# A change to a kernel

A Trainium2 kernel in raw Bass. Each change is traced through the code before it is run; then its result is given, and at the end why.

## The inputs

From the reference program:

~~~python
D_MODEL = 1024
BATCH = 1
SEQ = 512
DEPTH = 2
DEC_BATCH = 8
DEC_SEQ = 8
PAST_LEN = 4096
PAGE_SIZE = 128
D_MIX = D_MODEL
LRU_WIDTH = D_MIX // 4
LRU_BLOCKS = 4
LRU_BLOCK_W = LRU_WIDTH // LRU_BLOCKS
LRU_CONV_W = 4
LRU_C = 8.0
SC_WIDTH = D_MIX // 4
SC_CONV_W = 3
MLA_HEADS = 8
QK_NOPE = 64
QK_ROPE = 32
V_HEAD = (D_MIX - LRU_WIDTH - SC_WIDTH) // MLA_HEADS
Q_LORA = 256
KV_LORA = 128
ROPE_THETA = 10000.0
Q_BLOCK = 128
SM_SCALE = (QK_NOPE + QK_ROPE) ** -0.5
N_IN = 2 * LRU_WIDTH + 3 * SC_WIDTH + Q_LORA + KV_LORA + QK_ROPE
N_GROUPS = 4
EXPERTS_PER_GROUP = 4
N_EXPERTS = N_GROUPS * EXPERTS_PER_GROUP
TOP_K = 2
D_FF_EXPERT = D_MODEL // 4
ALPHA = (2 * DEPTH) ** 0.25
BETA = (8 * DEPTH) ** -0.25
LN_EPS = 1e-5
RMS_EPS = 1e-6
kernel_name = "hymba_rglru_sconv_mla_hmoe_step"
~~~

The reference program's inputs, by name, type and shape:

~~~text
x_prompt: float32 [1, 512, 1024]
x_sample: float32 [8, 8, 1024]
cache_ckv: float32 [2, 320, 128, 128]
cache_krope: float32 [2, 320, 128, 32]
state_lru_h: float32 [2, 8, 256]
state_lru_conv: float32 [2, 8, 3, 256]
state_sconv: float32 [2, 8, 2, 256]
page_table: int32 [8, 32]
w_in: float32 [2, 1024, 1696]
lru_conv_w: float32 [2, 4, 256]
lru_conv_b: float32 [2, 256]
lru_gate_x_w: float32 [2, 4, 64, 64]
lru_gate_x_b: float32 [2, 256]
lru_gate_a_w: float32 [2, 4, 64, 64]
lru_gate_a_b: float32 [2, 256]
lru_lambda: float32 [2, 256]
sc_conv_w: float32 [2, 3, 256]
q_norm_g: float32 [2, 256]
kv_norm_g: float32 [2, 128]
w_uq: float32 [2, 256, 768]
w_uk: float32 [2, 128, 8, 64]
w_uv: float32 [2, 128, 8, 64]
w_out: float32 [2, 1024, 1024]
ln_mix_g: float32 [2, 1024]
ln_mix_b: float32 [2, 1024]
router_group_w: float32 [2, 1024, 4]
router_group_b: float32 [2, 4]
router_expert_w: float32 [2, 1024, 16]
router_expert_b: float32 [2, 16]
w_gate: float32 [2, 16, 1024, 256]
w_up: float32 [2, 16, 1024, 256]
w_down: float32 [2, 16, 256, 1024]
ln_ffn_g: float32 [2, 1024]
ln_ffn_b: float32 [2, 1024]
~~~

## The kernel

This version passes the check below. Parts that the changes do not touch are left out, as marked.

~~~python
from contextlib import ExitStack
import numpy as np
import concourse.bass as bass
from concourse import mybir
F32 = mybir.dt.float32
I32 = mybir.dt.int32
ALU = mybir.AluOpType
ACT = mybir.ActivationFunctionType
AX = mybir.AxisListType.X
P = 128
D = 1024
DEPTH = 2
SEQ = 512
NB = 8
NS = 8
NTOK = SEQ + NB * NS
TILES = 5
KC = D // P
W = 256
NH, NOPE, ROPE, VH = 8, 64, 32, 64
QK = NOPE + ROPE
QL, R = 256, 128
PAST, PAGE = 4096, 128
KEYS_ROW = 8
ROWS_PAGE = PAGE // KEYS_ROW
PAGES_CH = P // ROWS_PAGE
CHUNKS = PAST // PAGE // PAGES_CH
NE, FF = 16, 256
C = 128
SCALE = QK ** -0.5
# ... lines 31 to 33 left out
OVER = 2 * NTOK // (C + 1)
SLOTS = (NE + OVER) * C
# ... lines 36 to 50 left out
def cols(t):
    return slice(P * t, P * t + rows(t))
# ... lines 53 to 56 left out
class Own:
    def __init__(self, eng, sem, base=0):
        self.eng, self.sem, self.base, self.n = eng, sem, base, 0
    def __call__(self, ins):
        self.n += 1
        ins.then_inc(self.sem, 1)
    def settle(self):
        self.eng.wait_ge(self.sem, self.base + self.n)
    def link(self, ins):
        self(ins)
        self.settle()
def build(nc, a, o):
    ctx = ExitStack()
    with ctx:
# ... lines 71 to 73 left out
        for name in ["x_loaded", "table_loaded", "const_loaded", "xs_zeroed", "arena_clear", "zero_ready",
                     "idx_base", "layer_end", "layer_go"]:
            lasting[name] = ctx.enter_context(nc.semaphore(name))
        x_loaded, table_loaded, const_loaded = (lasting[n] for n in ["x_loaded", "table_loaded", "const_loaded"])
        xs_zeroed, arena_clear, zero_ready = (lasting[n] for n in ["xs_zeroed", "arena_clear", "zero_ready"])
        idx_base, layer_end, layer_go = (lasting[n] for n in ["idx_base", "layer_end", "layer_go"])
        ring_loaded = [ctx.enter_context(nc.semaphore(f"ring_loaded{i}")) for i in range(RING)]
        kv_loaded = [ctx.enter_context(nc.semaphore(f"kv_loaded{i}")) for i in range(2 * CHUNKS)]
# ... lines 82 to 84 left out
        def sem(name):
            s = ctx.enter_context(nc.semaphore(name))
# ... lines 87 to 93 stand in the diff
        xt_made, xt_act, xt_dve = sem("xt_made"), sem("xt_act"), sem("xt_dve")
        fm_made, fm_act, fm_dve = sem("fm_made"), sem("fm_act"), sem("fm_dve")
# ... lines 96 to 106 left out
        s_made, s_taken, nm_ready, p_ready = sem("s_made"), sem("s_taken"), sem("nm_ready"), sem("p_ready")
        pt_made, pt_taken, pv_made, o_ready, ot_made, ot_taken = (
            sem("pt_made"), sem("pt_taken"), sem("pv_made"), sem("o_ready"), sem("ot_made"), sem("ot_taken"))
# ... lines 110 to 112 left out
        lat_made, lat_act, lat_dve = sem("lat_made"), sem("lat_act"), sem("lat_dve")
        sc_made, sc_taken = sem("sc_made"), sem("sc_taken")
# ... lines 115 to 120 stand in the diff
        rt_made, lg_ready, re_ready, le_ready, ree_ready = (
            sem("rt_made"), sem("lg_ready"), sem("re_ready"), sem("le_ready"), sem("ree_ready"))
# ... lines 123 to 135 left out
        X = sb("X", [P, TILES, D])
        xt_mem = sb("xt_mem", [P, KC * NTOK])
        ring = sb("ring", [P, RING, SLAB])
        catT = sb("catT", [P, KC, NTOK])
        CKV = sb("CKV", [P, TILES, R])
# ... lines 141 to 152 left out
        zero = sb("zero", [P, 256])
        arena = sb("arena", [P, 17800])
        small = sb("small", [P, 64])
        idx_f = sb("idx_f", [P, NB * CHUNKS])
        idx_i = sb("idx_i", [P, NB * CHUNKS], I32)
        idx_1 = sb("idx_1", [P, 2 * CHUNKS], I32)
        w12 = sb("w12", [P, 2, TILES])
        slot_i = sb("slot_i", [P, 2, TILES], I32)
        over_i = sb("over_i", [1, 1 + OVER], I32)
        PS = ctx.enter_context(nc.psum_tensor("PS", [P, 8, 512], F32))
        xT = xt_mem[:, :].rearrange("p (c t) -> p c t", c=KC)
# ... lines 164 to 169 stand in the diff
        ident = const[:, C_ID:C_ID + P]
        tri = const[:, C_TRI:C_TRI + P]
        ones = const[:, C_ONE:C_ONE + P]
        mask = const[:, C_MASK:C_MASK + SEQ]
        mask_new = const[0:NB * NS, C_NEW:C_NEW + NB * NH * NS]
# ... lines 175 to 182 left out
        table = arena[:, 512:768].bitcast(I32)
        at = [0]
        def take(n):
            at[0] += n
            assert at[0] <= 17800, at[0]
            return arena[:, at[0] - n:at[0]]
        def v3(ap, k):
            return ap.rearrange("p (a b) -> p a b", a=k)
        PT = v3(take(TILES * 416), TILES)
# ... lines 192 to 194 left out
        KT = v3(take(NH * SEQ)[0:QK, :], NH)
        V = v3(take(4 * NH * VH), 4)
        lru_at = at[0]
        xa_pad, z_pad, XC, SI, SR, A, U = (v3(take(2 * LP), 2) for _ in range(7))
        ZC = U
        rope_tmp = v3(take(4 * 640), 4)
        junk = take(QL)
# ... lines 202 to 208 stand in the diff
        ropT = take(2 * 2 * P).rearrange("p (b k n) -> p b k n", b=2, k=2)
        QLb = take(NB * NH * NS).rearrange("p (b h s) -> p b h s", b=NB, h=NH)
# ... lines 211 to 217 stand in the diff
        XE = v3(take(2 * D), 2)
        XET = take(2 * D).rearrange("p (b k n) -> p b k n", b=2, k=KC)
        SG = v3(take(2 * 2 * C), 2)
        HT = take(2 * 2 * C).rearrange("p (b k n) -> p b k n", b=2, k=2)
        YE = v3(take(2 * D), 2)
        G = take(4 * D).rearrange("p (b k n) -> p b k n", b=2, k=2)
# ... lines 224 to 231 stand in the diff
        eps = sb("eps", [P, 2])
        HS = sb("HS", [P, 2, NB])
        xs = nc.dram_tensor("xs", (SLOTS, D), F32, kind="Internal").ap()
        ys = nc.dram_tensor("ys", (SLOTS, D), F32, kind="Internal").ap()
# ... lines 236 to 255 left out
        def _(sp):
            sp.dma_start(const[:, :], a["const"]).then_inc(const_loaded, 16)
            sp.dma_start(X[:, 0:4, :], a["x_prompt"].rearrange("a (t p) d -> p (a t) d", p=P)).then_inc(x_loaded, 16)
            sp.dma_start(X[0:64, 4, :], a["x_sample"].rearrange("b s d -> (b s) d")).then_inc(x_loaded, 16)
            def w_in_load(l, n):
# ... lines 261 to 271 stand in the diff
                def expert_load(e, slot, k):
                    src = lay(a[["w_gate", "w_up", "w_down"][k]], l)[bass.ds(e, 1)]
                    if k < 2:
                        src = src.rearrange("e (p c) f -> (e p) (c f)", c=KC)
# ... lines 276 to 284 left out
                    sp.wait_ge(fm_made, 6 + 2 * n)
                    w_out_load(n)
# ... lines 287 to 292 stand in the diff
                sp.dma_start(lay(o["ckv_s"], l).rearrange("b s r -> (b s) r"), CKV[0:64, 4, :]).then_inc(out_stored, 16)
                sp.dma_start(lay(o["kr_s"], l).rearrange("b s r -> (b s) r"), KR[0:64, 4, :]).then_inc(out_stored, 16)
                sp.wait_ge(kn_made, NH)
                sp.dma_start(ln_rows, lay(a["ln_mix"], l).partition_broadcast(P)).then_inc(ln_loaded, 16)
# ... lines 297 to 304 left out
                sp.sem_inc(states_stored, 1)
# ... lines 306 to 310 left out
                sp.dma_start(ln_rows, lay(a["ln_ffn"], l).partition_broadcast(P)).then_inc(ln_loaded, 16)
# ... lines 312 to 314 left out
                def ye_store(e, q):
                    sp.wait_ge(ye_act, e + 1)
                    sp.wait_ge(ye_dve, e + 1)
                    sp.sem_inc(sp_held, 1)
                    sp.dma_start(ys.rearrange("(e s) d -> e s d", s=C)[bass.ds(e, 1)].rearrange("e s d -> (e s) d"),
                                 YE[:, q, :]).then_inc(ye_stored[q], 16)
                def moe_step(e, q, load_x=True, load_gu=True, load_dn=True):
                    if load_x:
                        sp.wait_ge(xet_made, 2 * e + 2)
                        sp.sem_inc(sp_held, 1)
                        xe_load(e + 2, q)
                    if load_gu:
                        sp.wait_ge(gu_made, e + 1)
                        sp.sem_inc(sp_held, 1)
# ... lines 329 to 350 left out
                for q in range(2):
                    sp.wait_ge(ye_stored[q], 16 * NE // 2)
                n_over = sp.value_load(over_i[0:1, 0:1], min_val=0, max_val=OVER)
                with sp.If(n_over > 0):
                    with sp.Fori(0, n_over) as i:
# ... lines 356 to 365 left out
                        sp.sem_inc(sp_held, 1)
# ... lines 367 to 369 left out
                        sp.sem_inc(sp_held, 1)
                sp.sem_inc(ov_done, 1)
# ... lines 372 to 375 left out
                sp.sem_inc(layer_end, 1)
                sp.wait_ge(layer_go, l + 1)
                sp.sem_inc(sp_held, 1)
            sp.dma_start(o["y_p"].rearrange("a (t p) d -> p (a t) d", p=P), X[:, 0:4, :]).then_inc(x_loaded, 16)
            sp.dma_start(o["y_s"].rearrange("b s d -> (b s) d"), X[0:64, 4, :]).then_inc(x_loaded, 16)
# ... lines 381 to 390 stand in the diff
                pool.wait_ge(states_stored, 1)
                pool.memset(QRB, 0.0).then_inc(qrb_zero, 1)
                def gather(b, q, g):
                    s = CHUNKS * q + g
                    pool.tensor_copy(idx_1[:, s:s + 1], idx_i[:, bass.ds(b * CHUNKS + g, 1)]).then_inc(slot_idx, 1)
                    pool.wait_ge(slot_idx, b * CHUNKS + g + 1)
                    pool.sem_inc(pool_held, 1)
# ... lines 398 to 404 left out
                with pool.Fori(0, NB // 2 - 1) as i:
                    for q in range(2):
                        for g in range(CHUNKS):
                            pool.wait_ge(pvl_made, (2 * i + q) * CHUNKS + g + 1)
# ... lines 409 to 414 left out
                pool.wait_ge(xs_zeroed, 32)
# ... lines 416 to 434 left out
                pool.sem_inc(pool_held, 1)
                pool.drain()
                pool.sem_clear(layer_range)
                pool.sem_inc(layer_go, 1)
        @block.scalar
        def _(act):
            act.wait_ge(const_loaded, 16)
            with act.Fori(0, DEPTH) as l:
# ... lines 443 to 445 left out
                act.dma_start(kvg[:, :], lay(a["kvg"], l).partition_broadcast(P)).then_inc(kvg_loaded, 16)
# ... lines 447 to 451 left out
                act.dma_start(rbias[:, :], lay(a["rbias"], l).partition_broadcast(P)).then_inc(rout_loaded, 16)
# ... lines 453 to 458 left out
                for m in range(2, 8):
                    act.wait_ge(fm_made, m + 1)
                    j = m % 2
                    if m < 6:
                        f = ACT.Gelu_apprx_tanh if m < 4 else ACT.Copy
# ... lines 464 to 471 stand in the diff
                    act.wait_ge(tm_made, t + 1)
                    act.activation(PT[0:rows(t), t, :], PS[0:rows(t), 4 + t % 4, 0:416], ACT.Copy).then_inc(tm_taken, 1)
                act.wait_ge(par_loaded, 16)
                for g in range(2):
                    for j in range(2):
                        n = 2 * g + j
                        act.wait_ge(gate_made, n + 1)
                        dst, bias = (SI, SR)[g], par[:, j, P_GXB + g:P_GXB + g + 1]
                        act.activation(dst[:, j, 0:512], PS[:, n % 2, :], ACT.Sigmoid, bias=bias)
                        act.activation(dst[:, j, 512:600], PS[:, 2 + n % 2, 0:88], ACT.Sigmoid, bias=bias).then_inc(gate_taken, 1)
                act.wait_ge(ssq_ready, 1)
                act.activation(RST, SSQ, ACT.Sqrt, bias=eps[:, 0:1]).then_inc(rms_ready, 1)
                for t in range(TILES):
                    act.wait_ge(kt_made, t + 1)
                    for k in range(2):
                        ins = act.activation(cqT[:, k, cols(t)], PS[:, t % 2, P * k:P * k + rows(t)], ACT.Identity,
                                             scale=par[:, k, P_QG:P_QG + 1])
# ... lines 489 to 491 left out
                act.activation(lam_t[:, 0:2], lam_t[:, 0:2], ACT.Ln, bias=1.0).then_inc(lam_ln, 1)
                def qt_copy(t):
# ... lines 494 to 496 left out
                    act.activation(dst, src, ACT.Copy).then_inc(qt_act, 1)
# ... lines 498 to 507 left out
                for h in range(NH):
                    act.wait_ge(kn_made, h + 1)
                    act.activation(KT[0:NOPE, h, :], PS[0:NOPE, h % 2, :], ACT.Copy).then_inc(kn_taken, 1)
                act.wait_ge(loga_ready, 1)
                act.activation(A[:, :, 0:600], SR[:, :, 0:600], ACT.Exp)
                act.activation(U[:, :, 0:600], SR[:, :, 0:600], ACT.Tanh, scale=-1.0).then_inc(expa_ready, 1)
                act.wait_ge(mult2_ready, 1)
                act.activation(U[:, :, 0:600], SR[:, :, 0:600], ACT.Sqrt).then_inc(mult_ready, 1)
                act.wait_ge(st_made, 1)
# ... lines 517 to 530 stand in the diff
                ot_copy(3)
# ... lines 532 to 567 stand in the diff
                    for t in range(TILES):
                        r = rows(t)
                        act.wait_ge(var_ready, n * TILES + t + 1)
                        act.activation(BN[0:r, t % 2, 14:15], BN[0:r, t % 2, 13:14], ACT.Sqrt, bias=eps[0:r, 1:2]
# ... lines 572 to 575 left out
                act.activation(rt[:, 100:120], rt[:, 100:120], ACT.Exp).then_inc(re_ready, 1)
                act.wait_ge(le_ready, 1)
                act.activation(rt[:, 240:260], rt[:, 240:260], ACT.Exp).then_inc(ree_ready, 1)
                act.wait_ge(scattered, l * (16 * 2 * TILES) + 16 * 2 * TILES)
                act.activation(X[:, 0:4, :], X[:, 0:4, :], ACT.Copy, scale=ALPHA)
                act.activation(X[0:64, 4, :], X[0:64, 4, :], ACT.Copy, scale=ALPHA).then_inc(ax_ready, 1)
                def xet_copy(e, q):
                    act.wait_ge(xet_made, 2 * e + 1)
                    act.activation(XET[:, q, 0:4, :], v3(PS[:, 0, :], 4), ACT.Copy).then_inc(xet_act, 1)
                def silu(e, q):
                    act.wait_ge(gu_made, e + 1)
                    act.activation(SG[:, q, :], PS[:, 2 + q, 0:2 * C], ACT.Silu).then_inc(silu_ready, 1)
                def ye_copy(e, q, wait_store):
# ... lines 589 to 591 left out
                    act.activation(YE[:, q, 0:512], PS[:, 4 + 2 * q, :], ACT.Copy).then_inc(ye_act, 1)
# ... lines 593 to 610 left out
                with act.If(n_over > 0):
                    with act.Fori(0, n_over) as i:
                        act.wait_ge(ov_pe, 3 * i + 1)
                        act.activation(XET[:, 0, 0:4, :], v3(PS[:, 0, :], 4), ACT.Copy).then_inc(ov_act, 1)
                        act.wait_ge(ov_pe, 3 * i + 2)
                        act.activation(SG[:, 0, :], PS[:, 2, 0:2 * C], ACT.Silu).then_inc(ov_act, 1)
                        act.wait_ge(ov_pe, 3 * i + 3)
                        act.wait_ge(ye_stored[0], 16 * NE // 2)
                        act.activation(YE[:, 0, 0:512], PS[:, 4, :], ACT.Copy).then_inc(ov_act, 1)
                stds(1)
                act.drain()
                act.sem_inc(layer_end, 1)
# ... lines 623 to 628 stand in the diff
            dve.wait_ge(const_loaded, 16)
            dve.wait_ge(table_loaded, 16)
            dve.wait_ge(arena_clear, 1)
            pages = v3(arena[:, 0:256], NB * CHUNKS)
            dve.tensor_tensor(pages, v3(table, NB * CHUNKS), sel.unsqueeze(1).to_broadcast([P, NB * CHUNKS, PAGES_CH]),
                              ALU.mult).then_inc(idx_base, 1)
            dve.wait_ge(idx_base, 4)
            dve.tensor_reduce(idx_f[:, :], pages, AX, ALU.add).then_inc(idx_base, 1)
            dve.wait_ge(idx_base, 5)
            dve.tensor_scalar(idx_f[:, :], idx_f[:, :], float(ROWS_PAGE), p16, ALU.mult, ALU.add).then_inc(idx_base, 1)
            dve.wait_ge(idx_base, 6)
            layer_rows = float(a["cache"].shape[0] // DEPTH)
            with dve.Fori(0, DEPTH) as l:
# ... lines 642 to 659 left out
                for j in range(2):
                    dve.wait_ge(fm_made, j + 1)
                    dve.tensor_copy(xa_pad[:, j, 3:3 + SEQ], PS[:, j, :])
                    dve.tensor_copy(seg_a(xa_pad, j, 3, NS), v3(PS[:, 2 + j, 0:64], NB)).then_inc(fm_dve, 1)
# ... lines 664 to 693 left out
                for t in range(TILES):
                    r = rows(t)
                    dve.wait_ge(tm_taken, t + 1)
                    for k, (lo, n) in enumerate([(0, QL), (QL, R)]):
                        own.link(dve.tensor_tensor_reduce(out=junk[0:r, 0:n], in0=PT[0:r, t, lo:lo + n], in1=PT[0:r, t, lo:lo + n],
                                                          scale=1.0 / n, scalar=0.0, op0=ALU.mult, op1=ALU.add,
                                                          accum_out=SSQ[0:r, 2 * t + k:2 * t + k + 1]))
# ... lines 701 to 751 left out
                dve.tensor_copy(KT[NOPE:QK, :, :], KRT[:, 0:SEQ].unsqueeze(1).to_broadcast([ROPE, NH, SEQ])).then_inc(kr_ready, 1)
# ... lines 753 to 758 left out
                dve.sem_inc(loga_ready, 1)
# ... lines 760 to 765 left out
                for t in range(4):
                    dve.wait_ge(v_made, t + 1)
                    dve.tensor_copy(V[:, t, :], PS[:, 4 + t, :]).then_inc(v_taken, 1)
                dve.wait_ge(mult_ready, 1)
                own.link(dve.tensor_tensor(SI[:, :, 0:600], SI[:, :, 0:600], U[:, :, 0:600], ALU.mult))
                for j in range(2):
# ... lines 772 to 783 left out
                    own(dve.tensor_copy(v3(ST[:, j, ST_S + 2:NST], NB), seg_z(z_pad, j, NS, 2)))
                own.settle()
                dve.sem_inc(st_ready, 1)
                dve.wait_ge(st_made, 1)
                def pt_copy(i):
                    n = i // NH + 1
# ... lines 790 to 814 stand in the diff
                        o_scale(qb - 1)
# ... lines 816 to 824 left out
                                    QTs[NOPE:QK, :, :].rearrange("p h (b s) -> p b h s", b=NB)).then_inc(qrb_ready, 1)
# ... lines 826 to 848 stand in the diff
                        dve.tensor_tensor(s, s, mb.unsqueeze(1).to_broadcast([P, KEYS_ROW, 64]), ALU.subtract).then_inc(sub_ready, 1)
                    dve.tensor_tensor(PNs[0:64, :], SN[:, bass.ds(b * 64, 64)], mb[0:64, :], ALU.subtract).then_inc(sub_ready, 1)
                def back_4(b, q):
                    dve.wait_ge(exp_ready, b * (CHUNKS + 1) + CHUNKS)
# ... lines 853 to 862 stand in the diff
                    if back:
                        back_2(b - 1, 1 - q)
                    lat_copy(b, 2)
                    if back:
                        back_3(b - 1, 1 - q)
# ... lines 868 to 875 stand in the diff
                    step(2 * i + 2, 0)
# ... lines 877 to 882 stand in the diff
                    r, v, bn = rows(t), VV[0:rows(t), t % 2, :], BN[0:rows(t), t % 2, :]
# ... lines 884 to 887 left out
                    own.link(dve.reciprocal(bn[:, 15:16], bn[:, 14:15]))
# ... lines 889 to 891 left out
                for t in range(TILES):
# ... lines 893 to 895 left out
                    dve.scalar_tensor_tensor(out=VV[0:r, t % 2, :], in0=X[0:r, t, :], scalar=ALPHA,
                                             in1=PS[0:r, b:b + 2, :].rearrange("p a b -> p (a b)"),
                                             op0=ALU.mult, op1=ALU.add).then_inc(y_taken, 1)
# ... lines 899 to 1042 left out
        def _(pe):
            pe.wait_ge(const_loaded, 16)
            pe.wait_ge(x_loaded, 32)
            with pe.Fori(0, DEPTH) as l:
# ... lines 1047 to 1134 left out
                for h in range(NH):
                    if h >= 2:
                        pe.wait_ge(kn_taken, h - 1)
                    pe.matmul(PS[0:NOPE, h % 2, :], w_uk[:, NOPE * h:NOPE * h + NOPE], CKT[:, 0:SEQ], start=True, stop=True).then_inc(kn_made, 1)
                pe.wait_ge(uv_loaded, 16)
                pe.wait_ge(q_taken, TILES)
                for t in range(4):
                    pe.matmul(PS[:, 4 + t, :], CKT[:, cols(t)], w_uv[:, :], start=True, stop=True).then_inc(v_made, 1)
                pe.wait_ge(st_ready, 1)
                pe.wait_ge(qt_act, TILES)
                for j in range(2):
                    ins = pe.transpose(PS[0:NST, 2, P * j:P * j + P], ST[:, j, :], ident)
# ... lines 1147 to 1162 stand in the diff
                    if h == 0 and qb >= 2:
# ... lines 1164 to 1178 stand in the diff
                pe.wait_ge(v_taken, 4)
# ... lines 1180 to 1188 stand in the diff
                    if i % NH == 3 and i > NH:
                        turn_o(i // NH - 1)
# ... lines 1191 to 1196 left out
                pe.wait_ge(ot_taken, 4)
                pe.wait_ge(qrb_ready, 4)
                pe.wait_ge(ql_taken, 1)
                pe.matmul(PS[0:64, 7, :], CKT[:, SEQ:NTOK], QLb.rearrange("p b h s -> p (b h s)"), start=True, stop=False)
                pe.matmul(PS[0:64, 7, :], KRT[:, SEQ:NTOK], QRB[0:ROPE, :, 0, :], start=False, stop=True).then_inc(sn_made, 1)
# ... lines 1202 to 1221 stand in the diff
                    n = b * CHUNKS + g
                    pe.wait_ge(lat_act, 2 * n + 2)
                    pe.wait_ge(lat_dve, n + 1)
                    if not (isinstance(b, int) and b == 0 and g < 2):
                        pe.wait_ge(sc_taken, n - 1)
                    bank = PS[:, 5 + g % 2, :]
                    qr = QRB[:, bass.ds(b, 1), :, :].rearrange("p b k c -> p (b k c)")
                    ql = QLb[:, bass.ds(b, 1), :, :].rearrange("p b h s -> p (b h s)")
                    for h in range(2):
                        pe.matmul(bank[:, 256 * h:256 * h + 256], ropT[:, g % 2, h, :], qr, start=True, stop=True)
                        for k in range(4 * h, 4 * h + 4):
                            ins = pe.matmul(bank[:, 64 * k:64 * k + 64], latT[:, g % 2, k, :], ql, start=False, stop=True,
                                            skip_group_check=True)
                    ins.then_inc(sc_made, 1)
# ... lines 1236 to 1259 stand in the diff
                    score_kv(b, q, 0)
# ... lines 1261 to 1273 stand in the diff
                        weigh_kv(b - 1, 1 - q, 2)
                        weigh_kv(b - 1, 1 - q, 3)
                        weigh_new(b - 1, 1 - q)
                pe.wait_ge(sn_taken, 1)
                step(0, 0, back=False)
# ... lines 1279 to 1283 left out
                spread_max(NB - 1)
                for g in range(CHUNKS):
# ... lines 1286 to 1291 stand in the diff
                pe.wait_ge(yc_act, 1)
                pe.wait_ge(yc_dve, 1)
# ... lines 1294 to 1410 left out
    both = np.concatenate([np.cos(ang), np.sin(ang)], 1).reshape(TILES, P, 32)
# ... lines 1412 to 1469 left out
~~~

## The check

Each version is built for the chip and then run in the instruction-level simulator with its race detector on. The run must end, and the outputs must be finite and agree with the reference within bounds. A version can fail by a data race, a semaphore race, a deadlock, NaN or inf, wrong values, a read of memory that it has not written, or a refusal by the build. The simulator fills memory that was never written with NaN and refuses most reads of bytes that still belong to an earlier tile. The race detector takes semaphore waits and drains, with what follows from them, as order. Queue order serves between TensorE's matmuls and transposes, except in the row-tile case below; on another engine it does not order a compute instruction's write after an earlier compute instruction's read, whatever the distance. It also counts as data races, when nothing orders them, two engines on one PSUM bank and 32-partition quadrant, reads included; two matmuls from different row tiles of one tiling mode into one bank and quadrant; and two Pool instructions in which different Q7 cores both read or both write the same 16 partitions, the cores being counted from each operand's start partition. A wait on an engine's compute instruction covers its earlier compute instructions. Most reads of SBUF or PSUM bytes last written under another tensor's name are refused, padding included.

## Change 1, to the kernel above

~~~diff
--- before.py
+++ after.py
@@ -87,7 +87,7 @@
             per_layer.append(s)
             return s
         dve_own, act_own = sem("dve_own"), sem("act_own")
-        dve_back = sem("dve_back")
+        dve_back, dve_max = sem("dve_back"), sem("dve_max")
         pe_held, pool_held, sp_held = sem("pe_held"), sem("pool_held"), sem("sp_held")
         par_loaded, uq_loaded, uk_loaded, uv_loaded = sem("par_loaded"), sem("uq_loaded"), sem("uk_loaded"), sem("uv_loaded")
         gatew_loaded, rout_loaded, kvg_loaded, ln_loaded = sem("gatew_loaded"), sem("rout_loaded"), sem("kvg_loaded"), sem("ln_loaded")
@@ -115,6 +115,7 @@
         m1_ready, mt_made, md_ready, mb_made = sem("m1_ready"), sem("mt_made"), sem("md_ready"), sem("mb_made")
         sub_ready, exp_ready, ps_ready = sem("sub_ready"), sem("exp_ready"), sem("ps_ready")
         pvl_made, sum_made, ol_taken = sem("pvl_made"), sem("sum_made"), sem("ol_taken")
+        olt_made, olt_taken = sem("olt_made"), sem("olt_taken")
         yc_made, yc_act, yc_dve = sem("yc_made"), sem("yc_act"), sem("yc_dve")
         y_made, y_taken = sem("y_made"), sem("y_taken")
         var_ready, std_ready, g_ready, x_ready = sem("var_ready"), sem("std_ready"), sem("g_ready"), sem("x_ready")
@@ -164,6 +165,7 @@
         QTp = xt_mem[0:QK, 0:NH * SEQ].rearrange("p (h t) -> p h t", h=NH)
         QTs = xt_mem[0:QK, NH * SEQ:KC * NTOK].rearrange("p (h t) -> p h t", h=NH)
         S_sb = xt_mem[:, 0:2 * CHUNKS * 512].rearrange("p (b g c) -> p b g c", b=2, g=CHUNKS)
+        OL = xt_mem[:, NH * SEQ:KC * NTOK]
         w_uq = wq_mem[:, 0:2 * 768].rearrange("p (k n) -> p k n", k=2)
         w_uk = wq_mem[:, 2 * 768:2 * D]
         ln_rows = wq_mem[:, :].rearrange("p (a n) -> p a n", a=2)
@@ -202,7 +204,8 @@
         ST = v3(take(2 * NST), 2)
         ST2 = take(2 * P)[0:NST, :]
         at[0] = lru_at
-        S2, P2, PT2 = (v3(take(2 * 512), 2) for _ in range(3))
+        S2 = v3(take(3 * 512), 3)
+        P2, PT2 = (v3(take(2 * 512), 2) for _ in range(2))
         O2 = v3(take(2 * 512), 2)
         at[0] = 0
         latT = take(2 * KEYS_ROW * P).rearrange("p (b k n) -> p b k n", b=2, k=KEYS_ROW)
@@ -211,7 +214,7 @@
         QRB = take(NB * 4 * 64).rearrange("p (b k c) -> p b k c", b=NB, k=4)
         SN = take(NB * 64)[0:64, :]
         OLT = take(NH * 64).rearrange("p (h t) -> p h t", h=NH)
-        M1, MD, PS1, PN, RS, PNs, MB = (take(n) for n in (2 * 64, P, 2 * 64, 2 * 64, 64, 64, 64))
+        M1, MD, PS1, PN, M2, PNs, MB = (take(n) for n in (2 * 64, P, 2 * 64, 2 * 64, 2 * 64, 64, 64))
         KV = take(2 * CHUNKS * KEYS_ROW * (R + ROPE)).rearrange("p (s n) -> p s n", s=2 * CHUNKS)
         at[0] = 0
         VV = v3(take(2 * D), 2)
@@ -224,8 +227,8 @@
         rt = take(1200)
         SSQ, RST = small[:, 0:10], small[:, 10:20]
         sp8, lam_t = small[:, 20:22], small[:, 22:26]
-        MX, NM = small[:, 26:28], small[:, 28:30]
-        MC = small[0:64, 30:31]
+        MX, NM = small[:, 26:29], small[:, 29:32]
+        MC, RS = small[0:64, 32:33], small[0:64, 33:34]
         BN = sb("BN", [P, 2, 16])
         LSUM = sb("LSUM", [P, 4, NH])
         RL = sb("RL", [P, 4, NH])
@@ -261,11 +264,6 @@
                 sp.dma_start(slab(n % RING), lay(a["w_in"], l)[:, n, :]).then_inc(ring_loaded[n % RING], 16)
             for n in range(RING):
                 w_in_load(0, n)
-            sp.wait_ge(zero_ready, 1)
-            sp.dma_start(xs.rearrange("(p k) (j n) -> p (k j) n", p=P, n=256),
-                         zero[:, :].unsqueeze(1).to_broadcast([P, SLOTS // P * 4, 256])).then_inc(xs_zeroed, 16)
-            sp.dma_start(ys[NE * C:SLOTS, :].rearrange("(p k) (j n) -> p (k j) n", p=P, n=256),
-                         zero[:, :].unsqueeze(1).to_broadcast([P, OVER * C // P * 4, 256])).then_inc(xs_zeroed, 16)
             with sp.Fori(0, DEPTH) as l:
                 def w_out_load(n):
                     sp.dma_start(slab(2 + n), lay(a["w_out"], l)[:, n, :]).then_inc(ring_loaded[2 + n], 16)
@@ -287,6 +285,12 @@
                 sp.wait_ge(tm_made, TILES)
                 w_out_load(3)
                 expert_load(0, 0, 0)
+                with sp.If(l < 1):
+                    sp.wait_ge(zero_ready, 1)
+                    sp.dma_start(xs.rearrange("(p k) (j n) -> p (k j) n", p=P, n=256),
+                                 zero[:, :].unsqueeze(1).to_broadcast([P, SLOTS // P * 4, 256])).then_inc(xs_zeroed, 16)
+                    sp.dma_start(ys[NE * C:SLOTS, :].rearrange("(p k) (j n) -> p (k j) n", p=P, n=256),
+                                 zero[:, :].unsqueeze(1).to_broadcast([P, OVER * C // P * 4, 256])).then_inc(xs_zeroed, 16)
                 sp.wait_ge(norm_ready, TILES + 1)
                 sp.dma_start(lay(o["ckv_p"], l).rearrange("b (t p) r -> p (b t) r", p=P), CKV[:, 0:4, :]).then_inc(out_stored, 16)
                 sp.dma_start(lay(o["kr_p"], l).rearrange("b (t p) r -> p (b t) r", p=P), KR[:, 0:4, :]).then_inc(out_stored, 16)
@@ -381,10 +385,8 @@
             sp.wait_ge(x_loaded, 64)
         @block.gpsimd
         def _(pool):
+            pool.dma_start(table, a["page_table"].partition_broadcast(P)).then_inc(table_loaded, 16)
             pool.memset(zero[:, :], 0.0).then_inc(zero_ready, 1)
-            pool.memset(arena[:, :], 0.0).then_inc(arena_clear, 1)
-            pool.wait_ge(arena_clear, 1)
-            pool.dma_start(table, a["page_table"].partition_broadcast(P)).then_inc(table_loaded, 16)
             with pool.Fori(0, DEPTH) as l:
                 pool.wait_ge(ot_taken, 4)
                 pool.wait_ge(pt_made, 4 * NH)
@@ -464,8 +466,6 @@
                         act.activation(catT[:, m - 2, 0:SEQ], PS[:, m % 2, :], f)
                         act.activation(catT[:, m - 2, SEQ:NTOK], PS[:, 2 + m % 2, 0:64], f).then_inc(fm_act, 1)
                     else:
-                        if m == 6:
-                            act.wait_ge(arena_clear, 1)
                         act.activation(z_pad[:, j, 2:2 + SEQ], PS[:, m % 2, :], ACT.Copy)
                         act.activation(seg_z(z_pad, j, 2, NS), v3(PS[:, 2 + m % 2, 0:64], NB), ACT.Copy).then_inc(fm_act, 1)
                 for t in range(TILES):
@@ -517,14 +517,14 @@
                 act.activation(ST2, PS[0:NST, 2, 0:2 * P], ACT.Copy).then_inc(st_taken, 1)
                 def ot_copy(qb):
                     act.wait_ge(ot_made, qb + 1)
-                    act.activation(catT[:, 4:8, P * qb:P * qb + P], v3(PS[:, 6 + qb % 2, :], 4), ACT.Copy).then_inc(ot_taken, 1)
+                    act.activation(catT[:, 4:8, P * qb:P * qb + P], v3(PS[:, 7, :], 4), ACT.Copy).then_inc(ot_taken, 1)
                 for i in range(4 * NH):
                     qb, h = i // NH, i % NH
                     nk = P * (qb + 1)
                     act.wait_ge(nm_ready, i + 1)
                     if i >= 2:
                         act.wait_ge(pt_made, i - 1)
-                    act.activation(P2[:, i % 2, 0:nk], S2[:, i % 2, 0:nk], ACT.Exp, bias=NM[:, i % 2:i % 2 + 1], scale=SCALE,
+                    act.activation(P2[:, i % 2, 0:nk], S2[:, i % 3, 0:nk], ACT.Exp, bias=NM[:, i % 3:i % 3 + 1], scale=SCALE,
                                    accum_out=LSUM[:, qb, h:h + 1]).then_inc(p_ready, 1)
                     if h == 3 and qb > 0:
                         ot_copy(qb - 1)
@@ -532,36 +532,38 @@
                 def lat_copy(b, g):
                     n = b * CHUNKS + g
                     act.wait_ge(lat_made, n * 3 + 1)
+                    act.activation(ropT[:, g % 2, :, :], v3(PS[:, 4, 0:256], 2), ACT.Copy).then_inc(lat_act, 1)
+                    act.wait_ge(lat_made, n * 3 + 2)
                     act.activation(latT[:, g % 2, 0:4, :], v3(PS[:, 2 * (g % 2), :], 4), ACT.Copy).then_inc(lat_act, 1)
-                    act.wait_ge(lat_made, n * 3 + 3)
-                    act.activation(ropT[:, g % 2, :, :], v3(PS[:, 4, 0:256], 2), ACT.Copy
-                                   ).then_inc(lat_act, 1)
                 def sc_copy(b, q, g):
                     act.wait_ge(sc_made, b * CHUNKS + g + 1)
                     act.activation(S_sb[:, q, g, :], PS[:, 5 + g % 2, :], ACT.Copy).then_inc(sc_taken, 1)
-                def exps(b, q):
-                    for g in range(CHUNKS):
+                def exps(b, q, *chunks):
+                    for g in chunks:
                         act.wait_ge(sub_ready, b * (CHUNKS + 1) + g + 1)
-                        act.activation(S_sb[:, q, g, :], S_sb[:, q, g, :], ACT.Exp, scale=SCALE).then_inc(exp_ready, 1)
-                    act.wait_ge(sub_ready, b * (CHUNKS + 1) + CHUNKS + 1)
-                    act.activation(PN[0:64, 64 * q:64 * q + 64], PNs[0:64, :], ACT.Exp, scale=SCALE).then_inc(exp_ready, 1)
+                        if g < CHUNKS:
+                            act.activation(S_sb[:, q, g, :], S_sb[:, q, g, :], ACT.Exp, scale=SCALE).then_inc(exp_ready, 1)
+                        else:
+                            act.activation(PN[0:64, 64 * q:64 * q + 64], PNs[0:64, :], ACT.Exp, scale=SCALE).then_inc(exp_ready, 1)
                 def step(b, q, back=True):
                     lat_copy(b, 0)
                     lat_copy(b, 1)
                     sc_copy(b, q, 0)
                     lat_copy(b, 2)
+                    if back:
+                        exps(b - 1, 1 - q, 0, 1)
                     sc_copy(b, q, 1)
                     lat_copy(b, 3)
+                    if back:
+                        exps(b - 1, 1 - q, 2, 3, 4)
                     sc_copy(b, q, 2)
-                    if back:
-                        exps(b - 1, 1 - q)
                     sc_copy(b, q, 3)
                 step(0, 0, back=False)
                 with act.Fori(0, NB // 2 - 1) as i:
                     step(2 * i + 1, 1)
                     step(2 * i + 2, 0)
                 step(NB - 1, 1)
-                exps(NB - 1, 1)
+                exps(NB - 1, 1, 0, 1, 2, 3, 4)
                 act.wait_ge(yc_made, 1)
                 act.activation(catT[0:64, 4:8, SEQ:NTOK], v3(PS[0:64, 0, 0:256], 4), ACT.Copy).then_inc(yc_act, 1)
                 def stds(n):
@@ -623,6 +625,7 @@
                 act.wait_ge(layer_go, l + 1)
         @block.vector
         def _(dve):
+            dve.memset(PT[64:P, 4, :], 0.0).then_inc(arena_clear, 1)
             dve.memset(eps[:, 0:1], RMS_EPS).then_inc(idx_base, 1)
             dve.memset(eps[:, 1:2], LN_EPS).then_inc(idx_base, 1)
             dve.memset(small[:, :], 1.0).then_inc(idx_base, 1)
@@ -790,25 +793,25 @@
                     dve.wait_ge(pt_made, i + 1)
                     if i >= 2:
                         dve.wait_ge(pv_made, i - 1)
-                    dve.tensor_copy(PT2[:, i % 2, 0:P * n], PS[:, 2 + i % 2, 0:P * n]).then_inc(pt_taken, 1)
+                    dve.tensor_copy(PT2[:, i % 2, 0:P * n], PS[:, 3 + i % 2, 0:P * n]).then_inc(pt_taken, 1)
                 def o_scale(qb):
                     dve.wait_ge(pv_made, NH * (qb + 1))
                     if qb >= 2:
                         dve.wait_ge(ot_made, qb - 1)
                     own.link(dve.reciprocal(RL[:, qb, :], LSUM[:, qb, :]))
-                    dve.tensor_tensor(v3(O2[:, qb % 2, :], NH), v3(PS[:, 4 + qb % 2, :], NH),
+                    dve.tensor_tensor(v3(O2[:, qb % 2, :], NH), v3(PS[:, 5 + qb % 2, :], NH),
                                       RL[:, qb, :].unsqueeze(2).to_broadcast([P, NH, VH]), ALU.mult).then_inc(o_ready, 1)
                 for i in range(4 * NH):
                     qb, h = i // NH, i % NH
                     nk = P * (qb + 1)
                     dve.wait_ge(s_made, i + 1)
-                    if i >= 2:
-                        dve.wait_ge(p_ready, i - 1)
-                    dve.tensor_tensor_reduce(out=S2[:, i % 2, 0:nk], in0=PS[:, i % 2, 0:nk], in1=mask[:, SEQ - nk:SEQ], scale=1.0,
-                                             scalar=-3e38, op0=ALU.add, op1=ALU.max, accum_out=MX[:, i % 2:i % 2 + 1]
+                    if i >= 3:
+                        dve.wait_ge(p_ready, i - 2)
+                    dve.tensor_tensor_reduce(out=S2[:, i % 3, 0:nk], in0=PS[:, i % 3, 0:nk], in1=mask[:, SEQ - nk:SEQ], scale=1.0,
+                                             scalar=-3e38, op0=ALU.add, op1=ALU.max, accum_out=MX[:, i % 3:i % 3 + 1]
                                              ).then_inc(s_taken, 1)
                     dve.wait_ge(s_taken, i + 1)
-                    dve.tensor_scalar(NM[:, i % 2:i % 2 + 1], MX[:, i % 2:i % 2 + 1], -SCALE, None, ALU.mult).then_inc(nm_ready, 1)
+                    dve.tensor_scalar(NM[:, i % 3:i % 3 + 1], MX[:, i % 3:i % 3 + 1], -SCALE, None, ALU.mult).then_inc(nm_ready, 1)
                     if i >= 1:
                         pt_copy(i - 1)
                     if h == 2 and qb > 0:
@@ -826,23 +829,29 @@
                 dve.wait_ge(sn_made, 1)
                 dve.tensor_tensor(SN, PS[0:64, 7, :], mask_new, ALU.add).then_inc(sn_taken, 1)
                 def lat_copy(b, g):
-                    dve.wait_ge(lat_made, (b * CHUNKS + g) * 3 + 2)
+                    dve.wait_ge(lat_made, (b * CHUNKS + g) * 3 + 3)
                     dve.tensor_copy(latT[:, g % 2, 4:8, :], v3(PS[:, 2 * (g % 2) + 1, :], 4)).then_inc(lat_dve, 1)
                 def back_1(b, q):
                     dve.wait_ge(sc_taken, b * CHUNKS + CHUNKS)
-                    chain = Own(dve, dve_back, b * 4)
-                    m1 = M1[:, 64 * q:64 * q + 64]
-                    chain.link(dve.tensor_reduce(m1, S_sb[:, q, :, :].rearrange("p g (k c) -> p c g k", c=64), mybir.AxisListType.XY, ALU.max))
+                    chain = Own(dve, dve_max, b * 3 + 1)
+                    m1, m2 = M1[:, 64 * q:64 * q + 64], M2[:, 64 * q:64 * q + 64]
+                    chain.link(dve.tensor_reduce(m1, S_sb[:, q, 3, :].rearrange("p (k c) -> p c k", c=64), AX, ALU.max))
+                    chain.link(dve.tensor_tensor(m1, m1, m2, ALU.max))
                     dve.tensor_tensor(m1[0:64, :], m1[0:64, :], SN[:, bass.ds(b * 64, 64)], ALU.max).then_inc(m1_ready, 1)
+                def back_0(b, q):
+                    dve.wait_ge(sc_taken, b * CHUNKS + CHUNKS - 1)
+                    chain = Own(dve, dve_max, b * 3)
+                    chain.link(dve.tensor_reduce(M2[:, 64 * q:64 * q + 64], S_sb[:, q, 0:3, :].rearrange("p g (k c) -> p c g k", c=64),
+                                                 mybir.AxisListType.XY, ALU.max))
                 def back_2(b, q):
-                    chain = Own(dve, dve_back, b * 4 + 1)
+                    chain = Own(dve, dve_back, b * 3)
                     dve.wait_ge(mt_made, b + 1)
-                    chain.link(dve.tensor_reduce(MC, PS[0:64, 7, 128:256], AX, ALU.max))
+                    chain.link(dve.tensor_reduce(MC, PS[0:64, 7, 256:384], AX, ALU.max))
                     dve.tensor_scalar(MD[0:64, :], ones[0:64, :], MC, None, ALU.mult).then_inc(md_ready, 1)
                 def back_3(b, q):
                     dve.wait_ge(mb_made, b + 1)
-                    chain = Own(dve, dve_back, b * 4 + 2)
-                    chain.link(dve.tensor_copy(MB, PS[:, 7, 256:320]))
+                    chain = Own(dve, dve_back, b * 3 + 1)
+                    chain.link(dve.tensor_copy(MB, PS[:, 7, 384:448]))
                     mb = MB
                     for g in range(CHUNKS):
                         s = v3(S_sb[:, q, g, :], KEYS_ROW)
@@ -853,10 +862,12 @@
                     dve.tensor_reduce(PS1[:, 64 * q:64 * q + 64], S_sb[:, q, :, :].rearrange("p g (k c) -> p c g k", c=64),
                                       mybir.AxisListType.XY, ALU.add).then_inc(ps_ready, 1)
                 def back_5(b, q):
-                    chain = Own(dve, dve_back, b * 4 + 3)
+                    chain = Own(dve, dve_back, b * 3 + 2)
                     dve.wait_ge(sum_made, b + 1)
-                    chain.link(dve.reciprocal(RS, PS[:, 7, 64:128]))
-                    dve.tensor_tensor(OLT[:, :, bass.ds(b * NS, NS)], v3(PS[:, 7, 0:64], NH), v3(RS, NH), ALU.mult).then_inc(ol_taken, 1)
+                    chain.link(dve.reciprocal(RS, PS[0:64, 7, 128:129]))
+                    dve.tensor_scalar(OL[64 * q:64 * q + 64, bass.ds((b // 2) * R, R)] if isinstance(b, int) else
+                                      OL[64 * q:64 * q + 64, bass.ds(b * (R // 2) - q * (R // 2), R)],
+                                      PS[0:64, 7, 0:R], RS, None, ALU.mult).then_inc(ol_taken, 1)
                 def step(b, q, back=True):
                     lat_copy(b, 0)
                     lat_copy(b, 1)
@@ -868,8 +879,10 @@
                     lat_copy(b, 3)
                     if back:
                         back_4(b - 1, 1 - q)
+                    back_0(b, q)
+                    back_1(b, q)
+                    if back:
                         back_5(b - 1, 1 - q)
-                    back_1(b, q)
                 step(0, 0, back=False)
                 with dve.Fori(0, NB // 2 - 1) as i:
                     step(2 * i + 1, 1)
@@ -877,6 +890,11 @@
                 step(NB - 1, 1)
                 for back in [back_2, back_3, back_4, back_5]:
                     back(NB - 1, 1)
+                dve.wait_ge(olt_made, 1)
+                for q in range(2):
+                    dve.tensor_copy(OLT.rearrange("p h (j q s) -> p j q h s", j=NB // 2, q=2)[:, :, q],
+                                    PS[:, 2, :].rearrange("p (j q h s) -> p j q h s", j=NB // 2, q=2, h=NH)[:, :, q]
+                                    ).then_inc(olt_taken, 1)
                 dve.wait_ge(yc_made, 1)
                 dve.tensor_copy(catT[64:P, 4:8, SEQ:NTOK], v3(PS[0:64, 1, 0:256], 4)).then_inc(yc_dve, 1)
                 def norm(n, t):
@@ -1147,16 +1165,16 @@
                 ins.then_inc(st_made, 1)
                 def scores(i):
                     qb, h = i // NH, i % NH
-                    if i >= 2:
-                        pe.wait_ge(s_taken, i - 1)
-                    pe.matmul(PS[:, i % 2, 0:P * (qb + 1)], QTp[:, h, cols(qb)], KT[:, h, 0:P * (qb + 1)], start=True, stop=True
+                    if i >= 3:
+                        pe.wait_ge(s_taken, i - 2)
+                    pe.matmul(PS[:, i % 3, 0:P * (qb + 1)], QTp[:, h, cols(qb)], KT[:, h, 0:P * (qb + 1)], start=True, stop=True
                               ).then_inc(s_made, 1)
                 def turn_p(i):
                     pe.wait_ge(p_ready, i + 1)
                     if i >= 2:
                         pe.wait_ge(pt_taken, i - 1)
                     for j in range(i // NH + 1):
-                        ins = pe.transpose(PS[:, 2 + i % 2, P * j:P * j + P], P2[:, i % 2, P * j:P * j + P], ident)
+                        ins = pe.transpose(PS[:, 3 + i % 2, P * j:P * j + P], P2[:, i % 2, P * j:P * j + P], ident)
                     ins.then_inc(pt_made, 1)
                 def weigh(i):
                     qb, h = i // NH, i % NH
@@ -1164,15 +1182,15 @@
                         pe.wait_ge(o_ready, qb - 1)
                     pe.wait_ge(pt_taken, i + 1)
                     for j in range(qb + 1):
-                        ins = pe.matmul(PS[:, 4 + qb % 2, VH * h:VH * h + VH], PT2[:, i % 2, P * j:P * j + P], V[:, j, VH * h:VH * h + VH],
+                        ins = pe.matmul(PS[:, 5 + qb % 2, VH * h:VH * h + VH], PT2[:, i % 2, P * j:P * j + P], V[:, j, VH * h:VH * h + VH],
                                         start=(j == 0), stop=(j == qb))
                     ins.then_inc(pv_made, 1)
                 def turn_o(qb):
                     pe.wait_ge(o_ready, qb + 1)
-                    if qb >= 2:
-                        pe.wait_ge(ot_taken, qb - 1)
+                    if qb >= 1:
+                        pe.wait_ge(ot_taken, qb)
                     for j in range(4):
-                        ins = pe.transpose(PS[:, 6 + qb % 2, P * j:P * j + P], O2[:, qb % 2, P * j:P * j + P], ident)
+                        ins = pe.transpose(PS[:, 7, P * j:P * j + P], O2[:, qb % 2, P * j:P * j + P], ident)
                     ins.then_inc(ot_made, 1)
                 pe.wait_ge(kn_taken, NH)
                 pe.wait_ge(kr_ready, 1)
@@ -1180,9 +1198,10 @@
                 pe.wait_ge(st_taken, 1)
                 pe.wait_ge(qt_dve, TILES)
                 scores(0)
+                scores(1)
                 for i in range(4 * NH):
-                    if i + 1 < 4 * NH:
-                        scores(i + 1)
+                    if i + 2 < 4 * NH:
+                        scores(i + 2)
                     turn_p(i)
                     if i >= 1:
                         weigh(i - 1)
@@ -1202,20 +1221,21 @@
                 def turn_kv(b, q, g):
                     n, s = b * CHUNKS + g, CHUNKS * q + g
                     pe.wait_ge(kv_loaded[s], l * (16 * NB // 2) + kv_count(b, q))
-                    if not (isinstance(b, int) and b == 0 and g < 2):
+                    first = isinstance(b, int) and b == 0
+                    lat = KV[:, s, 0:KEYS_ROW * R]
+                    rop = KV[:, s, KEYS_ROW * R:]
+                    if not (first and g == 0):
+                        pe.wait_ge(lat_act, 2 * n - 1)
+                    for k in range(2):
+                        ins = pe.transpose(PS[:, 4, P * k:P * k + P], rop[:, P * k:P * k + P], ident)
+                    ins.then_inc(lat_made, 1)
+                    if not (first and g < 2):
                         pe.wait_ge(lat_act, 2 * n - 2)
                         pe.wait_ge(lat_dve, n - 1)
-                    lat = KV[:, s, 0:KEYS_ROW * R]
-                    rop = KV[:, s, KEYS_ROW * R:]
                     for h in range(2):
                         for k in range(4):
                             ins = pe.transpose(PS[:, 2 * (g % 2) + h, P * k:P * k + P], lat[:, P * (4 * h + k):P * (4 * h + k) + P], ident)
                         ins.then_inc(lat_made, 1)
-                    if not (isinstance(b, int) and b == 0 and g == 0):
-                        pe.wait_ge(lat_act, 2 * n)
-                    for k in range(2):
-                        ins = pe.transpose(PS[:, 4, P * k:P * k + P], rop[:, P * k:P * k + P], ident)
-                    ins.then_inc(lat_made, 1)
                 def kv_count(b, q):
                     return 16 * (b // 2 + 1) if isinstance(b, int) else b * 8 + (16 - 8 * q)
                 def score_kv(b, q, g):
@@ -1236,24 +1256,25 @@
                 def turn_max(b, q):
                     pe.wait_ge(m1_ready, b + 1)
                     pe.sem_inc(pe_held, 1)
-                    pe.transpose(PS[0:64, 7, 128:256], M1[:, 64 * q:64 * q + 64], ident).then_inc(mt_made, 1)
+                    pe.transpose(PS[0:64, 7, 256:384], M1[:, 64 * q:64 * q + 64], ident).then_inc(mt_made, 1)
                 def spread_max(b):
                     pe.wait_ge(md_ready, b + 1)
-                    pe.matmul(PS[:, 7, 256:320], MD[0:64, :], ident[0:64, 0:64], start=True, stop=True).then_inc(mb_made, 1)
+                    pe.matmul(PS[:, 7, 384:448], MD[0:64, :], ident[0:64, 0:64], start=True, stop=True).then_inc(mb_made, 1)
                 def weigh_kv(b, q, g):
                     pe.wait_ge(exp_ready, b * (CHUNKS + 1) + g + 1)
                     lat = KV[:, CHUNKS * q + g, 0:KEYS_ROW * R]
                     for k in range(KEYS_ROW):
-                        ins = pe.matmul(PS[:, 7, 0:64], lat[:, P * k:P * k + P], S_sb[:, q, g, 64 * k:64 * k + 64],
+                        ins = pe.matmul(PS[0:64, 7, 0:R], S_sb[:, q, g, 64 * k:64 * k + 64], lat[:, P * k:P * k + P],
                                         start=(g == 0 and k == 0), stop=False)
                     ins.then_inc(pvl_made, 1)
                 def weigh_new(b, q):
                     pe.wait_ge(exp_ready, b * (CHUNKS + 1) + CHUNKS + 1)
+                    pe.sem_inc(pe_held, 1)
                     pn = PN[0:64, 64 * q:64 * q + 64]
-                    pe.matmul(PS[:, 7, 0:64], CKV[0:64, 4, :], pn, start=False, stop=True)
+                    pe.matmul(PS[0:64, 7, 0:R], pn, CKV[0:64, 4, :], start=False, stop=True)
                     pe.wait_ge(ps_ready, b + 1)
-                    pe.matmul(PS[:, 7, 64:128], ones, PS1[:, 64 * q:64 * q + 64], start=True, stop=False)
-                    pe.matmul(PS[:, 7, 64:128], ones[0:64, :], pn, start=False, stop=True).then_inc(sum_made, 1)
+                    pe.matmul(PS[0:64, 7, 128:136], PS1[:, 64 * q:64 * q + 64], ones[:, 0:8], start=True, stop=False)
+                    pe.matmul(PS[0:64, 7, 128:136], pn, ones[0:64, 0:8], start=False, stop=True).then_inc(sum_made, 1)
                 def step(b, q, back=True):
                     turn_kv(b, q, 0)
                     turn_kv(b, q, 1)
@@ -1261,13 +1282,14 @@
                     if back:
                         turn_max(b - 1, 1 - q)
                     turn_kv(b, q, 2)
-                    score_kv(b, q, 1)
                     if back:
                         spread_max(b - 1)
+                    score_kv(b, q, 1)
                     turn_kv(b, q, 3)
+                    if back:
+                        weigh_kv(b - 1, 1 - q, 0)
                     score_kv(b, q, 2)
                     if back:
-                        weigh_kv(b - 1, 1 - q, 0)
                         weigh_kv(b - 1, 1 - q, 1)
                     score_kv(b, q, 3)
                     if back:
@@ -1286,6 +1308,10 @@
                     weigh_kv(NB - 1, 1, g)
                 weigh_new(NB - 1, 1)
                 pe.wait_ge(ol_taken, NB)
+                for j in range(NB // 2):
+                    ins = pe.transpose(PS[:, 2, P * j:P * j + P], OL[:, R * j:R * j + R], ident)
+                ins.then_inc(olt_made, 1)
+                pe.wait_ge(olt_taken, 2)
                 for h in range(NH):
                     ins = pe.matmul(PS[0:VH, h % 2, 64 * (h // 2):64 * (h // 2) + 64], w_uv[:, VH * h:VH * h + VH], OLT[:, h, :], start=True, stop=True)
                 ins.then_inc(yc_made, 1)
~~~

### Trace

1. Hunks in order.
- New semaphores: dve_max, olt_made, olt_taken.
- OL is an alias of xt_mem columns 4096 to 4608.
- S2 gets three slots. P2, PT2 and O2 move up by 512, 512 and 512 columns.
- M2 (128 columns) replaces RS in the arena. MX and NM get three columns; MC and RS go to small[0:64, 32] and [0:64, 33].
- The xs/ys zeroing moves into `with sp.If(l < 1)`.
- Pool's arena memset goes. DVE now clears PT[64:128, 4], and ACT drops its arena_clear wait.
- Attention PSUM: scores in banks 0-2, turned P in 3-4, PV in 5-6, turned O in 7.
- Decode: the rope transpose comes first, exps are split, back_0 is added, and back_1 moves before back_5.
- Bank 7: sums at 0:128 and 128:136, turned max at 256:384, spread max at 384:448. The output is now [64, R], stored in OL and turned through bank 2 at the end.

2. Space. latT 2048, ropT 512, QLb 512, QRB 2048, SN 512 and OLT 512 give 6144. M1, MD, PS1, PN and M2 add 640, PNs and MB 128, giving 6912. KV adds 10240: 17152 columns against 17800. S2+P2+PT2+O2 is 1536+1024+1024+1024 = 4608 columns, inside the room of seven LP pairs.

3. Does the missing arena clear leave unwritten reads? The table is columns 512:768 and pages 0:256. PT[64:P, 4] starts at 1664, so the DVE memset touches neither. DVE still waits `table_loaded, 16`. The pad fills are in lines 642 to 659 and later, which are left out, so nothing is claimed about them. The act wait that left went with the pool memset that left.

4. Can the moved zeroing hang or race? SP waits zero_ready in layer 0, and Pool's memset of zero precedes its loop. Both DMAs raise xs_zeroed to 32, and `pool.wait_ge(xs_zeroed, 32)` precedes the scatter. In layer 1 the value is still 32, because the semaphore is lasting. This closes.

5. Prompt attention. scores(0) and scores(1) run freely. At i=0, scores(2) takes bank 2; its earlier ACT reader (ST2) is covered by `pe.wait_ge(st_taken, 1)`. scores(3) waits s_taken 1 before reusing bank 0, and scores(31) waits s_taken 29. DVE at i=3 waits p_ready 1 before S2 slot 0, which also protects NM column 0. Turned P in banks 3 and 4 follows v_taken 4. turn_o(1) waits ot_taken 1, which ACT raises at i=11, well before PE's i=19. No cycle appears.

6. Latent counts. For chunk n, ropT is lat_made 3n+1 and lat_act 2n+1; the latent halves are lat_made 3n+2 and 3n+3. Bank 4 is rewritten after lat_act 2n-1, the rope copy of n-1. Banks 0-3 wait lat_act 2n-2 and lat_dve n-1, the copies of n-2. score_kv waits lat_act 2n+2, so both ACT copies are in.

7. Step order as a deadlock question. PE: turn 0, turn 1, score 0, turn_max, turn 2, spread_max, score 1, turn 3, weigh 0, score 2. ACT's exps 0,1 come after lat_copy 2 and need sub_ready, hence mb_made, which PE raises before score 1. DVE back_0 waits sc_taken 4b+3, and PE's score 2 needs only exp 0. Progress holds.

8. Own-chain bases. back_0 uses dve_max 3b to 3b+1, and back_1 uses 3b+1 to 3b+3. dve_back goes 3b, 3b+1, 3b+2 through back_2, back_3, back_5. The counts are consistent.

9. OL and OLT. For b=2i, q=0, the offset is 2i*64 = 128i. For b=2i+1, q=1, it is (2i+1)*64-64 = 128i. For b=6 and 7 the integers give 384. All eight [64,128] pieces fill [128,512]. The transposes put column 128j+64q+8h+s in bank 2, and the copy sends it to OLT head h, token 8(2j+q)+s. The views have three free dims. QTs under OL was last read before qrb_ready and ql_taken, which PE waited on before any sum_made.

10. Bank 7 accumulation. weigh_kv's start at g=0, k=0 comes after turn_max and spread_max of the same b. The sum group's start comes after the `stop=True` of the output group, so cleared bits lose nothing; the Trainium skill's PSUM page says a start clears the whole bank over the written quadrants.

11. Now bank 7 between engines. back_5(b-1) reads PS[0:64, 7, 128:129] and PS[0:64, 7, 0:R]. DVE's step is now
`back_0(b, q)`, `back_1(b, q)`, then `back_5(b - 1, 1 - q)`.
So m1_ready b+1 rises before back_5(b-1). Then turn_max(b) on PE, which waits `m1_ready, b + 1`, writes PS[0:64, 7, 256:384] with no cover from that wait. Is there another?
Middle trip, b=3: turn_max(3) is in step 4, after score_kv(4, 0, 0), which waits lat_dve 17. That is DVE's lat_copy(4, 0), later in DVE's program than back_5(2). It covers the read, so the loop is safe.

12. Last trip, b=7. turn_max(7) stands outside a step. Lines 1279 to 1283 are left out, but exactly five lines fit there: the Fori, its two steps, step(NB-1, 1) and turn_max(NB-1, 1), after which spread_max(NB-1) is printed. The diff changes none of them, and DVE's back_2(7) needs mt_made 8.
PE's step 7 ends with weigh_new(6), which raises sum_made 7. PE then needs only m1_ready 8. DVE raised that in back_1(7), needing sc_taken 32, and then waits sum_made 7 for back_5(6).
So the DVE reciprocal and tensor_scalar read bank 7, partitions 0-63, while PE transposes M1 into bank 7, partitions 0-63. There is no later lat_copy to cover them. `pe.wait_ge(ol_taken, NB)` comes only after weigh_new(7).
Columns differ, but the PSUM page makes any two engines on one bank and quadrant a collision. In the old order back_1(7) followed back_5(6), so m1_ready 8 carried this order.

13. Does anything else order them? The only wait between sum_made 7 and turn_max(7) is m1_ready 8. `pe.sem_inc(pe_held, 1)` waits for nothing. The pair is also close in time: both start from the end of weigh_new(6).

14. Weighing. Layout, indices, accumulation and counts hold. The fault met first is the unordered bank 7 pair after decode step 7 in layer 0: back_5(6) on DVE against turn_max(7) on PE. It holds on every schedule for a detector that uses waits as order. The unseen pad fills are the lesser doubt. The forecast is a data race.

Verdict before the run: it fails with a data race (chance of passing: 7 in 100).

### Result

The version failed with a data race.

~~~text
PsumBankConflict: PSUM bank conflict (core 0): DVE READ(PS) and the earlier PE WRITE(PS) both use PSUM bank 7, partitions 0-31, and nothing orders them: the earlier instruction is PE instruction #1500 and engine DVE is only synchronized with PE instructions through #1499.
Prior Instruction I-4233 :  PE Matmult out=[dt.float32@PS_set+3840:[[4096, 64], [1, 128]]] in=[dt.float32@const_set:[[1634, 128], [1, 128]], dt.float32@arena_set+6208:[[17800, 128], [1, 64]]] start_tensor_calc=True stop_tensor_calc=True is_transpose=True tile_size=(128, 64) tile_position=(0, 0)  update:S[mt_made]++1
Current Instruction I-2214 : DVE Reciprocal wait:S[sum_made]>=7 out=[dt.float32@small_set+33:[[64, 64], [1, 1]]] in=[dt.float32@PS_set+3712:[[4096, 64], [1, 1]]]  update:S[dve_back]++1
~~~

## Trying a fix

Steps 11 to 13 found it: PE #1500 is `turn_max(7)`, writing `PS_set+3840` (bank 7, column 256); the DVE `Reciprocal` at `PS_set+3712` (column 128), waiting `sum_made` 7, is `back_5(6)`. Repair: `turn_max` must await `ol_taken` 7; restoring DVE's order would undo the intended change.

~~~diff
--- before.py
+++ after.py
@@ -1255,4 +1255,6 @@
                     ins.then_inc(sc_made, 1)
                 def turn_max(b, q):
+                    if isinstance(b, int):
+                        pe.wait_ge(ol_taken, b)
                     pe.wait_ge(m1_ready, b + 1)
                     pe.sem_inc(pe_held, 1)
~~~

`ol_taken` 7 comes from the second bank 7 read of `back_5(6)` and covers its reciprocal. `back_5(6)` needs only `sum_made` 7, raised earlier on PE, so no cycle appears; `turn_max(6)` likewise waits 6. Loop trips keep their `lat_dve` cover. The eighth increment follows the new wait through `sum_made` 8. The remaining risk is a hidden fault in the final OL turn or in layer 1; a pass is likely. Chance of passing: 84 in 100.

The patched version passed the check.

The pass confirms that `ol_taken` 7 orders `back_5(6)` before `turn_max(7)` in the simulator; the patched version was not run on a chip. It cures the fault and keeps the new step order, giving up only the overlap of those two. The wait for 6 in `turn_max(6)` adds no order, since `lat_dve` already covers it. The printed lines show no further place to mend. The change's other hunks were not tested alone.

## Why change 1 failed

The check and the Trainium skill's PSUM page give the deciding rule: two engines that use one bank and quadrant with nothing to order them can collide, whatever the columns. Before the change, DVE ran `back_5` ahead of `back_1`, so the wait on `m1_ready` covered the reads on the last trip too. By that page a chip would be harmed when the two overlap (status 1004, wrong reads); that was not run.

The trace in hindsight. The forecast was right. Step 12 decided it, after step 11 saw `back_1` move and cleared the loop. The attention, latent and chain counts of steps 5, 6 and 8 recount, as do the 17152 columns in step 2 and the OL offsets in step 9. Step 12 inferred the left-out tail from "exactly five lines fit there"; the message's q=1 source and `sum_made>=7` bear it out. Step 14's "in layer 0" is likely, since the message names no layer. The pad fills that step 3 left open rest on left-out lines; the pass of the patched version, whose patch leaves them alone, settles them for the simulator only.

To carry over. When one engine's steps are reordered so that a semaphore rises before a PSUM read or write it used to follow, check every PSUM access of another engine that waits on it, reads included, by bank and quadrant, especially the last trip outside the loop, where the next step's waits no longer cover the pair.
